# A change to a kernel

A Trainium2 kernel in raw Bass. Each change is traced through the code before it is run; then its result is given, and at the end why.

## The inputs

From the reference program:

~~~python
D_MODEL = 2048
BATCH = 1
SEQ = 256
DEPTH = 2
C_A = 512
H_B = 16
HEAD_DIM = 64
C_B = H_B * HEAD_DIM
C_C = 512
POOL_WINDOWS = (2, 4, 8, 16)
N_POOL_GROUPS = len(POOL_WINDOWS)
C_G = C_C // N_POOL_GROUPS
MIX_WIDTH = C_A + C_B + C_C
IN_WIDTH = 2 * C_A + 3 * C_B + C_C
CONV_WIDTH = 31
CONV_HALF = CONV_WIDTH // 2
DILATED_PATTERNS = ((128, 1), (512, 4), (2048, 16))
ATTN_BLOCK = 64
ROT_DIM = HEAD_DIM // 4
ROPE_THETA = 500000.0
FFN_HIDDEN = int(math.ceil((8 * D_MODEL / 3) / 256) * 256)
EPS = 1e-6
NEG = -1e30
DEPTH_2 = 1
D_MIX = D_MODEL
D_A = D_MIX // 4
D_B = D_MIX // 4
D_C = D_MIX // 4
D_D = D_MIX // 4
GDN_HEAD_DIM = 128
GDN_HEADS = D_A // GDN_HEAD_DIM
GDN_CONV = 4
GDN_CHUNK = 64
GDN_CHUNK_LOG2 = 6
LRU_BLOCKS = 8
LRU_BLOCK_DIM = D_B // LRU_BLOCKS
LRU_CONV = 4
LRU_C = 8.0
SGU_GROUPS = 4
SGU_GROUP_DIM = D_C // SGU_GROUPS
SGU_CHUNK = 128
SCONV_WIDTH = 3
D_FF = (D_MODEL * 11) // 4
FFN_CONV = 3
_drawn_inputs = setup_inputs
def setup_inputs(seed=0):
    out = dict(first_inputs(seed))
    for name, value in second_inputs(seed + 1).items():
        if name != "x":
            out[name + "_2"] = value
    return out
def setup_inputs(seed=0):
    import zlib
    import numpy as np
    out = dict(_drawn_inputs(seed))
    spreads = {}
    factors = {'conv_ln_b': 3.332,
     'gdn_norm_w_2': 4.47,
     'lru_conv_b_2': 8.0,
     'lru_ba_2': 200.0,
     'lru_bx_2': 64.0,
     'sgu_ln_w_2': 143.401,
     'sgu_ln_b_2': 200.0,
     'sgu_b_2': 95.551,
     'ffn_conv_b_2': 8.0,
     'lru_wa_2': 3.282}
    for name, (base, spread) in spreads.items():
        noise = np.random.default_rng([zlib.crc32(name.encode()), seed]).standard_normal(out[name].shape)
        drawn = base * np.exp(spread * noise) if base else spread * noise
        out[name] = __import__('jax').numpy.asarray(drawn.astype(out[name].dtype))
    for name, factor in factors.items():
        out[name] = (out[name] * factor).astype(out[name].dtype)
    return out
~~~

## The kernel

This version passes the check below. Parts that the changes do not touch are left out, as marked.

~~~python
from contextlib import ExitStack
import numpy as np
import concourse.bass as bass
from concourse import mybir
F32 = mybir.dt.float32
F32R = mybir.dt.float32r
ALU = mybir.AluOpType
ACT = mybir.ActivationFunctionType
AX = mybir.AxisListType.X
P = 128
S = 256
NT = S // P
D = 2048
KT = D // P
FF = 5632
FKT = FF // P
DEPTH = 2
EPS = 1e-6
NEG = -1e30
RING = 4
CHUNK = 512
UNIT = 1024
C_ID, C_ONE, C_CAUSAL, C_STRICT, C_CAUSAL_T, C_TRIL = (P * i for i in range(6))
C_ROPE = 6 * P
C_END = C_ROPE + 2 * NT * 8
K_BIAS = 0
K_INV = 2 * S
K_END = K_INV + 4 * S
# ... lines 29 to 54 left out
U_LAYER = U_IN1 + U_OUT + U_UP + U_DOWN
U_IN2 = 11 * 8
T_IN1, N_IN1, T_LAYER = 3, 6, 3 + 22
OUT_ORDER = [0, 1, 2, 3, 12, 13, 14, 15, 4, 5, 6, 7, 8, 9, 10, 11]
TAPS = 31
HEADS = 16
TURN_QK_BANK = [2, 6, 2, 4]
score_bank = lambda h: 2 if h < 8 else 4 + h % 2
SCORES_AT = [47 + 2 * h for h in range(8)] + [69 + h for h in range(8)]
TURN_AT = [s + 1 for s in SCORES_AT]
OUTPUT_AT = [s + 2 for s in SCORES_AT[:8]] + [72, 73, 73] + [74 + h for h in range(5)]
POOL_AT, POOL_RMS_AT = 40, 42
TURN_QK_AT = [44, 46, 64, 67]
CONV_FROM, MEAN_AT, VAR_AT, RMS_AT = 16, 59, 61, 63
SQUARES_AT = [65, 65, 75, 78]
# ... lines 70 to 72 left out
BA = 2048
OUT_ORDER2 = [4, 5, 6, 7, 8, 9, 10, 11, 0, 1, 2, 3, 12, 13, 14, 15]
GATES_SPLIT_AT, GATES_AT = 7, 9
LRU_CONV_AT, LRU_MIX_AT, LRU_A_AT, LRU_SCAN_AT, LRU_SQ_AT, LRU_RMS_AT = 8, 13, 14, 15, 17, 18
GCUM_AT, DECAY_AT, DECAY_T_AT, DECAY_EXP_AT, DECAY_MASK_AT = 19, 20, 21, 22, 23
CONV_AT, SILU_AT, L2_AT = (24, 32, 40), (28, 36, 44), (29, 37)
KK_AT, K_TURN_AT, KQ_AT, P_TURN_AT = 38, 39, 40, 41
POWER_AT, PRODUCT_AT = [42 + 2 * r for r in range(5)], [43 + 2 * r for r in range(5)]
V_TURN_AT, GATED_AT, WU_AT = 45, (47, 49, 51), 53
STATE_AT, CHUNK_AT = (0, 57, 60, 63), (55, 58, 61, 64)
GDN_SQ_AT, GDN_RMS_AT, GDN_TURN_AT, Z_AT = 65, 66, 67, 50
SGU_GELU_AT, SGU_MEAN_AT, SGU_NORM_AT, SGU_U_AT, SGU_W_AT, SGU_MIX_AT, SGU_RMS_AT, SGU_TURN_AT = 56, 57, 59, 68, 66, 69, 70, 72
SC_MUL_AT, SC_CONV_AT, SC_OUT_AT, SC_SQ_AT, SC_RMS_AT, SC_SPLIT_AT = 80, 81, 87, 88, 89, 90
def build(nc, a, out, stop=None):
    with ExitStack() as ctx:
        def sb(name, shape, dt=F32):
            return ctx.enter_context(nc.sbuf_tensor(name, shape, dt))
        def sem(name):
            return ctx.enter_context(nc.semaphore(name))
        x = sb("x", [P, NT, D])
        with nc.sbuf_tensor("XT", [P, KT, 2, S], F32R) as XT:
            pass
        XS = sb("XS", [P, KT * 2 * S])
        WS = sb("WS", [P, RING, UNIT])
        WH = sb("WH", [P, RING, UNIT], F32R)
        WL = sb("WL", [P, RING, UNIT], F32R)
        XL = sb("XL", [P, 4, S])
# ... lines 100 to 102 left out
        C = sb("C", [P, C_END])
        PR = sb("PR", [P, 512])
        ROWS = sb("ROWS", [P, 2, P])
        SM = sb("SM", [P, 164])
        w_bah = sb("w_bah", [P, KT, 8], F32R)
        w_bal = sb("w_bal", [P, KT, 8], F32R)
        with nc.sbuf_tensor("HT", [P, FKT, 2, S], F32R) as HT:
            pass
        SCR = sb("SCR", [P, FKT * 2 * S])
        PS = ctx.enter_context(nc.psum_tensor("PS", [P, 8, CHUNK], F32))
        def scr(at, *dims):
            n = int(np.prod(dims))
            v = SCR[:, at:at + n]
            if len(dims) == 2:
                v = v.rearrange("p (a b) -> p a b", a=dims[0])
            if len(dims) == 3:
                v = v.rearrange("p (a b c) -> p a b c", a=dims[0], b=dims[1])
            return v
# ... lines 121 to 125 left out
        HP = S + TAPS - 1
        hpad = scr(2048, 4, HP)
        acc = scr(3192, 4, S)
        UP = S + 16
# ... lines 130 to 135 left out
        KC = scr(19768, K_END)
# ... lines 137 to 149 left out
        LB = DEPTH
        TB, NB = LB * T_LAYER, LB * N_IN1
# ... lines 152 to 174 left out
        conv_j = C[:, C_ROPE:C_ROPE + 32].rearrange("p (k g n) -> p k g n", k=4, g=2)
# ... lines 176 to 199 left out
        GDN_CW, F_CW = 93, 141
        G_PRE, G_FFN, G_MIX, CONV_B, LN_G, LN_B, POOL_SC, CONV_W = 0, 16, 32, 48, 52, 56, 60, 64
# ... lines 202 to 235 left out
        s_zs, s_y2h, s_y2t, s_cj = (sem("s2_" + n) for n in "zs y2h y2t cj".split())
# ... lines 237 to 239 left out
            def load(q, i, src, width):
                sp.wait_ge(s_lo, 4 * q + i + 1)
                dst = WS[:, i % RING, :]
                if width:
                    dst = dst.rearrange("p (k n) -> p k n", n=width)
                sp.dma_start(dst, src).then_inc(s_stage[i % RING], 16)
            def chunk512(q, w, c):
                for i in range(8):
                    load(q, i, w[2 * i * P:(2 * i + 2) * P, c].rearrange("(k p) n -> p k n", p=P), CHUNK)
            def out_proj(q, w):
                for c in range(2):
                    for i, kt in enumerate(OUT_ORDER):
                        load(q, 16 * c + i, w[kt * P:(kt + 1) * P, c * 1024:(c + 1) * 1024], 0)
            def down_proj(q, w):
                for c in range(2):
                    with sp.Fori(0, FKT // 4) as r:
                        rows = w.rearrange("(r k p) n -> r k p n", k=4, p=P)
                        for i in range(4):
                            load(q + r + 11 * c, i, rows[r, i, :, c * 1024:(c + 1) * 1024], 0)
# ... lines 259 to 323 left out
            def root_of_sums(k):
                act.wait_ge(s_col, 4 * l + k + 1)
                act.activation(XL[:, 0, :], PS[:, 3, 0:S], ACT.Sqrt, scale=1.0 / 512, bias=epsc).then_inc(s_std, 1)
# ... lines 327 to 382 left out
        def ffn_act(act, splits, evac_low, q, l, ti):
            with act.Fori(0, 11) as j:
                qj = q + 4 * j
                splits(qj, 4, 12)
                evac_low(qj, 7, ti + 2 * j, 0)
                act.wait_ge(s_freeT, ti + 2 * j + 1)
                act.activation(f3(T1), f3(T1), ACT.Silu).then_inc(s_act, 1)
                splits(qj, 12, 20)
                evac_low(qj, 15, ti + 2 * j + 1, 4)
                act.wait_ge(s_h, 11 * l + j + 1)
                act.activation(HT[:, bass.ds(4 * j, 4), 0, :], f3(T3), ACT.Copy).then_inc(s_hh, 1)
        act_chain, dve_chain = [0], [0]
        def mixers2_act(act, u):
            def link(ins):
                act_chain[0] += 1
                ins.then_inc(s_ac, 1)
                act.wait_ge(s_ac, act_chain[0])
            def root_of_sums(k):
                act.wait_ge(s_csum, k)
                act.activation(XL[:, 0, :], PS[:, 6, 0:S], ACT.Sqrt, scale=1.0 / 512, bias=epsc).then_inc(s_crt, 1)
            def high(i0, src, g):
                for i in range(4):
                    act.activation(XT[:, OUT_ORDER2[i0 + i], 0, :], src[:, i, :], ACT.Copy, scale=g(i)).then_inc(s_y2h, 1)
# ... lines 406 to 455 left out
            if u in SILU_AT:
# ... lines 457 to 460 left out
                if k < 2:
                    act.wait_ge(s_qs, k + 1)
                    act.wait_ge(s_l2m if k else s_cn, 1)
                    act.activation(XL[:, :, :], y, ACT.Square).then_inc(s_l2s, 1)
            if u in L2_AT:
                k = L2_AT.index(u)
                act.wait_ge(s_l2m, k + 1)
                if k:
                    act.wait_ge(s_l2n, 1)
                act.activation(f3(T2), quad(2), ACT.Sqrt, scale=1.0 if k else 128.0, bias=epsc if k else epsc_q).then_inc(s_l2r, 1)
            if u in (K_TURN_AT, V_TURN_AT):
                k = int(u == V_TURN_AT)
# ... lines 473 to 530 left out
                                        accum_out=cs[:, t:t + 1]))
                act.activation(cr, cs, ACT.Sqrt, scale=1.0 / 512, bias=epsc).then_inc(s_groot, 1)
            if u == SGU_TURN_AT:
                act.wait_ge(s_gyt, 2)
                link(act.activation(sgu_yT, quad(6), ACT.Copy))
            if u == SC_OUT_AT:
                act.wait_ge(s_cn, 1)
                high(0, lru_xc, lambda i: col(G2_GRP + i))
                high(4, sgu_yT, lambda i: col(G2_GRP + 4 + i))
                high(8, gdn_yT, lambda i: col(G2_GDN))
            if u == SC_SQ_AT:
                act.wait_ge(s_sy, 1)
                act.activation(sqs, sc_b, ACT.Square).then_inc(s_csq, 1)
            if u == SC_RMS_AT:
                act.wait_ge(s_l2m, 2)
                root_of_sums(2)
            if u == SC_SPLIT_AT:
                act.wait_ge(s_cn, 2)
                high(12, sc_b, lambda i: col(G2_GRP + 8 + i))
        def ffn2_act(act, splits, evac_low, q):
            ti = TB
            splits(q, 4, 6)
            with act.Fori(0, 11) as j:
                qj = q + 4 * j
                for g, dst in ((0, T2), (1, T3)):
                    splits(qj, 6 + 8 * g, 12 + 8 * g)
                    evac_low(qj, 7 + 8 * g, ti + 2 * j + g, 4 * g)
                    act.wait_ge(s_freeT, ti + 2 * j + g + 1)
                    act.wait_ge(s_cj, j + 1)
                    for n in range(4):
                        ins = act.activation(f3(dst)[:, n, :], ffn_pad[:, n, 2:2 + S], ACT.Identity, scale=conv_j[:, 2, g, n:n + 1],
                                             bias=conv_j[:, 3, g, n:n + 1])
                    ins.then_inc(s_tap, 1)
                    splits(qj, 12 + 8 * g, 14 + 8 * g)
                    if g == 0:
                        act.wait_ge(s_fc, 2 * j + 1)
                        act.activation(f3(T2), f3(T2), ACT.Gelu_apprx_tanh).then_inc(s_act, 1)
                act.wait_ge(s_h, 11 * LB + j + 1)
                act.activation(HT[:, bass.ds(4 * j, 4), 0, :], f3(T3), ACT.Copy).then_inc(s_hh, 1)
        @block.scalar
        def _(act):
            def split(q, i):
                act.wait_ge(s_stage[i % RING], 16 * (q + i // RING + 1))
                act.wait_ge(s_pe, 4 * q + i + 1)
                act.activation(WH[:, i % RING, :], WS[:, i % RING, :], ACT.Copy).then_inc(s_hi, 1)
            def splits(q, i0, i1):
                for i in range(i0, i1):
                    split(q, i)
            def product_done(q, i):
                act.wait_ge(s_pe, 4 * q + i + 5)
            def evac_low(q, i, ti, base):
                product_done(q, i)
                act.wait_ge(s_freeT, ti)
                act.activation(XL[:, :, :], PS[:, base:base + 4, S:2 * S], ACT.Copy).then_inc(s_xl, 1)
            def norm_in(n, g, q):
                def root(t):
                    act.wait_ge(s_sst, 2 * n + t + 1)
                    act.activation(rms[:, t:t + 1], ss[:, t:t + 1], ACT.Sqrt, scale=1.0 / D, bias=epsc).then_inc(s_rms, 1)
                def scale_half(t):
                    act.wait_ge(s_rinv, 2 * n + t + 1)
                    act.activation(xs[:, t, 1024:2048], x[:, t, 1024:2048], ACT.Copy, scale=rinv[:, t:t + 1]).then_inc(s_xs2, 1)
                for t in range(NT):
                    for c in range(2):
                        if (t, c) == (1, 1):
                            root(0)
                        act.wait_ge(s_x, 4 * n + 2 * t + c + 1)
                        act.activation(junk[:, t, c * 1024:(c + 1) * 1024], x[:, t, c * 1024:(c + 1) * 1024], ACT.Square,
                                       accum_out=ssp[:, 2 * t + c:2 * t + c + 1]).then_inc(s_ss, 1)
                scale_half(0)
                root(1)
                scale_half(1)
                split(q, 3)
                for kt in range(KT):
                    if kt % 2 == 0:
                        act.wait_ge(s_tr, 8 * n + kt // 2 + 1)
                    act.activation(XT[:, kt, 0, :], PS[:, kt // 2, (kt % 2) * S:(kt % 2 + 1) * S], ACT.Copy,
                                   scale=col(g + kt)).then_inc(s_xh, 1)
            def load_post_weight(gname_row):
                for h in range(2):
                    act.dma_start(gbc[h][:, 0:1024], gname_row[:, h * 1024:(h + 1) * 1024].to_broadcast((P, 1024))).then_inc(s_gb, 16)
            def post_squares(m, c):
                for t in range(NT):
                    if t + c:
                        act.wait_ge(s_sf, 4 * m + 2 * c + t)
                    act.activation(XL[:, :, :].rearrange("p a b -> p (a b)"),
                                   PS[:, 4 * c + 2 * t:4 * c + 2 * t + 2, :].rearrange("p a b -> p (a b)"), ACT.Square,
                                   accum_out=ssf[:, 2 * c + t:2 * c + t + 1]).then_inc(s_sf, 1)
            def post_root(m):
                act.wait_ge(s_sfs, m + 1)
                act.activation(rmsf, ssf2, ACT.Sqrt, scale=1.0 / D, bias=epsc).then_inc(s_rf, 1)
            def y_high(kt, src, g):
                act.activation(XT[:, kt, 0, :], src, ACT.Copy, scale=g).then_inc(s_yh, 1)
            def wide_phase(q, m, n_units, first=4, last=False):
                for c in range(2):
                    splits(q, n_units * c + (4 if c else first), n_units * (c + 1) + (4, 0 if last else 3)[c])
                    product_done(q, n_units * c + n_units - 1)
                    post_squares(m, c)
                post_root(m)
# ... lines 629 to 631 left out
            with act.Fori(0, DEPTH) as l:
                q = l * (U_LAYER // 4)
                act.wait_ge(s_prt, 2 * l + 2)
                act.activation(PR[:, 0:64], PS[:, 0, 0:64], ACT.Copy).then_inc(s_par, 1)
                act.activation(PR[:, 64:64 + P], PS[:, 0, P:2 * P], ACT.Copy).then_inc(s_par, 1)
                act.wait_ge(s_par, 2 * l + 2)
                norm_in(2 * l, G_PRE, q)
# ... lines 639 to 641 left out
                for c in range(9):
# ... lines 643 to 646 left out
                    if c < 3:
                        evac_low(q, 8 * c + 7, ti + c, 4 * (c % 2))
                        if c == 1:
                            act.wait_ge(s_freeT, ti + 2)
                            act.activation(f3(T1), gT, ACT.Sigmoid).then_inc(s_sg, 1)
                    else:
                        n = c - 3
                        base = 4 * (c % 2)
                        dst = (q_nat, k_nat, v_nat)[n % 3]
                        half = n // 3
                        product_done(q, 8 * c + 7)
                        for t in range(NT):
                            ins = act.activation(dst[:, t, half * 512:(half + 1) * 512], PS[:, base + t, :], ACT.Copy,
                                                 scale=0.125 if n % 3 == 0 else 1.0)
                        ins.then_inc(s_freeN, 1)
                    if c == 3:
                        act.wait_ge(s_glu, l + 1)
                        load_post_weight(a["g_post_mix"][bass.ds(l, 1)])
                    if c == 8:
                        for i in range(8):
                            kt = OUT_ORDER[i]
                            act.wait_ge(s_ya if i < 4 else s_ycn, l + 1)
                            y_high(kt, (acc if i < 4 else ycT)[:, i % 4, :], col(G_MIX + kt))
                    mixers_act(act, l, 8 * c + 7)
                for u in range(U_IN1, U_IN1 + 8):
                    split(q, u + RING)
                    mixers_act(act, l, u)
                for i in range(8):
                    if i % 2 == 0:
                        act.wait_ge(s_ybt, 4 * l + i // 2 + 1)
                    y_high(4 + i, PS[:, 4 + i // 2, (i % 2) * S:(i % 2 + 1) * S], col(G_MIX + 4 + i))
                wide_phase(q + U_IN1 // 4, 2 * l, KT, 12)
                norm_in(2 * l + 1, G_FFN, q + (U_IN1 + U_OUT) // 4)
                ffn_act(act, splits, evac_low, q + (U_IN1 + U_OUT) // 4, l, ti + T_IN1)
                act.wait_ge(s_h, 11 * l + 11)
                load_post_weight(a["g_post_ffn"][bass.ds(l, 1)])
                wide_phase(q + (U_IN1 + U_OUT + U_UP) // 4, 2 * l + 1, FKT)
            a2 = lambda n: a[n + "_2"][0]
            act.wait_ge(s_prt2, 5)
            for r, (at, n) in enumerate(((0, 93), (GDN_CW, 48), (F_CW, 128), (F_CW + 128, 128), (F_CW + 256, 96))):
                act.activation(PR[:, at:at + n], PS[:, r // 4, (r % 4) * P:(r % 4) * P + n], ACT.Copy).then_inc(s_par2, 1)
            act.wait_ge(s_par2, 5)
            norm_in(2 * LB, G2_PRE, DEPTH * (U_LAYER // 4))
            act.dma_start(w_ba, a2("w_in")[:, BA:BA + 8].rearrange("(k p) n -> p k n", p=P)).then_inc(s_w2, 16)
            act.dma_start(a_log, a["gdn_a_log_2"].to_broadcast((P, 4))).then_inc(s_w2, 16)
# ... lines 692 to 700 left out
            for c, name in enumerate(IN2):
                for i in range(8):
                    split(q, 8 * c + i + RING)
                    if i < 7:
                        mixers2_act(act, 8 * c + i)
                product_done(q, 8 * c + 7)
                base = 4 * (c % 2)
                act.activation(dst2[name], PS[:, base:base + 2, :] if name in BY_TOKEN2 else quad(base), ACT.Copy).then_inc(s_freeN, 1)
                mixers2_act(act, 8 * c + 7)
            for u in range(U_IN2, U_IN2 + 8):
                split(q, u + RING)
                mixers2_act(act, u)
            q += U_IN2 // 4
            load_post_weight(a["post_mix_norm_2"])
            wide_phase(q, 2 * LB, KT, 12)
            norm_in(2 * LB + 1, G2_FFN, q + U_OUT // 4)
            q += U_OUT // 4
            ffn2_act(act, splits, evac_low, q)
            act.wait_ge(s_h, 11 * LB + 11)
            load_post_weight(a["post_ffn_norm_2"])
            q += U_UP // 4
            wide_phase(q, 2 * LB + 1, FKT, 6, last=True)
        def mixers_dve(dve, l, u):
            def scale_by_root(k, y, signal):
                dve.wait_ge(s_std, 3 * l + k + 1)
                dve.reciprocal(XL[:, 1, :], XL[:, 0, :]).then_inc(s_rstd, 1)
                dve.wait_ge(s_rstd, 3 * l + k + 1)
                dve.tensor_tensor(y, y, XL[:, 1:2, :].to_broadcast((P, 4, S)), ALU.mult).then_inc(signal, 1)
            for h in heads_at(SCORES_AT, u):
                if h == 0:
                    dve.wait_ge(s_kc, 32 * (l + 1))
                dve.wait_ge(s_S, 16 * l + h + 1)
                if h >= 2:
                    dve.wait_ge(s_p, 16 * l + h - 1)
                dve.scalar_tensor_tensor(out=neg_s[:, h % 2, :], in0=PS[:, score_bank(h), :], scalar=-1.0,
                                         in1=KC[:, K_BIAS:K_BIAS + 2 * S], op0=ALU.mult, op1=ALU.subtract).then_inc(s_sb, 1)
                dve.wait_ge(s_sb, 16 * l + h + 1)
                dve.tensor_reduce(neg_max[:, 2 * (h % 2):2 * (h % 2) + 2],
                                  neg_s[:, h % 2, :].rearrange("p (t k) -> p t k", t=NT), AX, ALU.min).then_inc(s_nm, 1)
            for h in heads_at(OUTPUT_AT, u):
                if h % 4 == 3:
                    g = h // 4
                    dve.wait_ge(s_o, 16 * l + h + 1)
                    dve.reciprocal(rden[:, 8 * g:8 * g + 8], den[:, 8 * g:8 * g + 8]).then_inc(s_rd, 1)
                    dve.wait_ge(s_rd, 4 * l + g + 1)
                    o = PS[:, 7, :].rearrange("p (h t e) -> p h t e", h=4, t=NT)
                    r = rden[:, 8 * g:8 * g + 8].rearrange("p (h t) -> p h t", t=NT)
                    dst = y_b[:, :, 256 * g:256 * g + 256].rearrange("p t (h e) -> p h t e", e=64)
                    dve.tensor_tensor(dst, o, r[:, :, :, None].to_broadcast((P, 4, NT, 64)), ALU.mult).then_inc(s_yb, 1)
            if u == POOL_RMS_AT:
                scale_by_root(0, ycT, s_ycn)
            if u == MEAN_AT:
                dve.wait_ge(s_cv, 4 * TAPS * (l + 1))
                dve.wait_ge(s_col, 4 * l + 2)
                for n in range(4):
                    ins = dve.scalar_tensor_tensor(out=acc[:, n, :], in0=PS[:, 3, 0:S], scalar=-1.0 / 512, in1=acc[:, n, :],
                                                   op0=ALU.mult, op1=ALU.add)
                ins.then_inc(s_lna, 1)
            if u == VAR_AT:
                dve.wait_ge(s_lna, 3 * l + 1)
                scale_by_root(1, acc, s_lna)
            if u == RMS_AT:
                scale_by_root(2, acc, s_ya)
            if u == SQUARES_AT[3]:
                dve.wait_ge(s_ssb, 8 * l + 8)
                dve.tensor_reduce(ssb, ssb4, AX, ALU.add).then_inc(s_sbs, 1)
                dve.wait_ge(s_rb, l + 1)
                dve.reciprocal(rinvb, rmsb).then_inc(s_rbi, 1)
                dve.wait_ge(s_rbi, l + 1)
                for t in range(NT):
                    dve.tensor_scalar(yb_n[:, t, :], y_b[:, t, :], rinvb[:, t:t + 1], None, ALU.mult).then_inc(s_ybn, 1)
        def ffn_dve(dve, splits, evac, q, l, ti):
            with dve.Fori(0, 11) as j:
                qj = q + 4 * j
                splits(qj, 4, 12)
                evac(ti + 2 * j, 0, f3(T1))
                splits(qj, 12, 20)
                evac(ti + 2 * j + 1, 4, f3(T2))
                dve.wait_ge(s_act, 11 * l + j + 1)
                dve.wait_ge(s_freeT, ti + 2 * j + 2)
                dve.tensor_tensor(f3(T3), f3(T1), f3(T2), ALU.mult).then_inc(s_h, 1)
                dve.wait_ge(s_hh, 11 * l + j + 1)
                dve.tensor_tensor(HT[:, bass.ds(4 * j, 4), 1, :], f3(T3), HT[:, bass.ds(4 * j, 4), 0, :].bitcast(F32),
                                  ALU.subtract).then_inc(s_ht, 1)
        def causal_taps(dve, dst, pad, tile0, tiles, w0, b0, signal, done, i0, i1):
            for i in range(i0, i1):
                j, tile = i // 4, tile0 + i % 4
                w = col(w0 + tiles * j + tile)
                if j == 0:
                    if b0 is None:
                        ins = dve.tensor_scalar(dst[:, tile, :], pad[:, tile, 0:S], w, None, ALU.mult)
                    else:
                        ins = dve.tensor_scalar(dst[:, tile, :], pad[:, tile, 0:S], w, col(b0 + tile), ALU.mult, ALU.add)
                else:
                    dve.wait_ge(signal, done + i - 3)
                    ins = dve.scalar_tensor_tensor(out=dst[:, tile, :], in0=pad[:, tile, j:j + S], scalar=w,
                                                   in1=dst[:, tile, :], op0=ALU.mult, op1=ALU.add)
                ins.then_inc(signal, 1)
        def mixers2_dve(dve, u):
            def link(ins):
                dve_chain[0] += 1
                ins.then_inc(s_dc, 1)
                dve.wait_ge(s_dc, dve_chain[0])
            def over_root(k, y, signal):
                dve.wait_ge(s_crt, k)
                link(dve.reciprocal(XL[:, 1, :], XL[:, 0, :]))
                dve.tensor_tensor(y, y, XL[:, 1:2, :].to_broadcast((P, 4, S)), ALU.mult).then_inc(signal, 1)
            def low(i0, src, g):
                for i in range(4):
                    kt = OUT_ORDER2[i0 + i]
                    dve.wait_ge(s_y2h, i0 + i + 1)
                    dve.scalar_tensor_tensor(out=XT[:, kt, 1, :], in0=src[:, i, :], scalar=g(i),
                                             in1=XT[:, kt, 0, :].bitcast(F32), op0=ALU.mult, op1=ALU.subtract).then_inc(s_y2t, 1)
# ... lines 814 to 816 left out
            if u == GATES_AT:
                dve.wait_ge(s_ba, 1)
                ba = PS[:, 7, 0:16].rearrange("p (t n) -> p t n", t=NT)
                link(dve.tensor_tensor(gate_in[:, 0:8].rearrange("p (t h) -> p t h", t=NT), ba[:, :, 4:8],
                                       dt_bias[:, None, :].to_broadcast((P, NT, 4)), ALU.add))
                dve.tensor_scalar(gate_in[:, 8:12], PR[:, L_LAM:L_LAM + 4], -1.0, None, ALU.mult).then_inc(s_gin, 1)
                dve.wait_ge(s_gin, 1)
                dve.wait_ge(s_gln, 3)
# ... lines 825 to 918 left out
            for n in range(4):
# ... lines 920 to 924 left out
                if n < 3 and u == CHUNK_AT[n]:
# ... lines 926 to 929 left out
                    for h in range(4):
                        if n == 0:
                            ins = dve.tensor_copy(state[:, h, :], PS[:, 6, h * P:(h + 1) * P])
                        else:
                            m = 4 * t + h
                            ins = dve.scalar_tensor_tensor(out=state[:, h, :], in0=state[:, h, :],
# ... lines 936 to 976 left out
                dve.wait_ge(s_groot, 2)
                link(dve.reciprocal(ci, cr))
                for t in range(NT):
                    dve.tensor_scalar(sgu_v[:, t, :], sgu_v[:, t, :], ci[:, t:t + 1], None, ALU.mult).then_inc(s_gyn, 1)
            if u == SC_MUL_AT:
                dve.wait_ge(s_freeN, NB + 10)
                link(dve.tensor_tensor(sc_pad[:, :, 2:2 + S], sc_pad[:, :, 2:2 + S], sc_c, ALU.mult))
            if SC_CONV_AT <= u < SC_CONV_AT + 3:
                k = u - SC_CONV_AT
                causal_taps(dve, sc_c, sc_pad, 0, 4, S_CW, None, s_scv, 0, 4 * k, 4 * k + 4)
            if u == SC_OUT_AT:
                low(0, lru_xc, lambda i: col(G2_GRP + i))
                dve.wait_ge(s_freeN, NB + 11)
                dve.wait_ge(s_scv, 12)
                dve.tensor_tensor(sc_b, sc_b, sc_c, ALU.mult).then_inc(s_sy, 1)
                low(4, sgu_yT, lambda i: col(G2_GRP + 4 + i))
                low(8, gdn_yT, lambda i: col(G2_GDN))
            if u == SC_RMS_AT:
                over_root(2, sc_b, s_cn)
            if u == SC_SPLIT_AT:
                low(12, sc_b, lambda i: col(G2_GRP + 8 + i))
        def ffn2_dve(dve, splits, evac, q):
            ti = TB
            dve.memset(ffn_pad[:, :, 0:2], 0.0)
            splits(q, 4, 6)
            with dve.Fori(0, 11) as j:
                qj = q + 4 * j
                for k in range(4):
                    for g in range(2):
                        ins = dve.tensor_copy(conv_j[:, k, g, :], PR[:, bass.ds(4 * j + (F_CW + 88 * k + 44 * g), 4)])
                ins.then_inc(s_cj, 1)
                for g, dst in ((0, T2), (1, T3)):
                    splits(qj, 6 + 8 * g, 12 + 8 * g)
                    evac(ti + 2 * j + g, 4 * g, ffn_pad[:, :, 2:2 + S])
                    dve.wait_ge(s_tap, 2 * j + g + 1)
                    for k in range(2):
                        if k:
                            dve.wait_ge(s_scv, 12 + 2 * j + g + 1)
                        for n in range(4):
                            ins = dve.scalar_tensor_tensor(out=f3(dst)[:, n, :], in0=ffn_pad[:, n, k:k + S],
                                                           scalar=conv_j[:, k, g, n:n + 1], in1=f3(dst)[:, n, :],
                                                           op0=ALU.mult, op1=ALU.add)
                        ins.then_inc(s_fc if k else s_scv, 1)
                        splits(qj, 12 + 8 * g + k, 13 + 8 * g + k)
                dve.wait_ge(s_act, 11 * LB + j + 1)
                dve.wait_ge(s_fc, 2 * j + 2)
                dve.tensor_tensor(f3(T3), f3(T3), f3(T2), ALU.mult).then_inc(s_h, 1)
                dve.wait_ge(s_hh, 11 * LB + j + 1)
                dve.tensor_tensor(HT[:, bass.ds(4 * j, 4), 1, :], f3(T3), HT[:, bass.ds(4 * j, 4), 0, :].bitcast(F32),
                                  ALU.subtract).then_inc(s_ht, 1)
        @block.vector
        def _(dve):
            def split(q, i):
                dve.wait_ge(s_hi, 4 * q + i + 1)
                dve.tensor_tensor(WL[:, i % RING, :], WS[:, i % RING, :], WH[:, i % RING, :].bitcast(F32),
                                  ALU.subtract).then_inc(s_lo, 1)
            def splits(q, i0, i1):
                for i in range(i0, i1):
                    split(q, i)
            def evac(ti, base, dst):
                dve.wait_ge(s_xl, ti + 1)
                dve.tensor_tensor(dst, PS[:, base:base + 4, 0:S], XL[:, :, :], ALU.add).then_inc(s_freeT, 1)
            def norm_in(n, g, q):
                for t in range(NT):
                    dve.wait_ge(s_ss, 4 * n + 2 * t + 2)
                    dve.tensor_tensor(ss[:, t:t + 1], ssp[:, 2 * t:2 * t + 1], ssp[:, 2 * t + 1:2 * t + 2], ALU.add).then_inc(s_sst, 1)
                    dve.wait_ge(s_rms, 2 * n + t + 1)
                    dve.reciprocal(rinv[:, t:t + 1], rms[:, t:t + 1]).then_inc(s_rinv, 1)
                    dve.wait_ge(s_rinv, 2 * n + t + 1)
                    dve.tensor_scalar(xs[:, t, 0:1024], x[:, t, 0:1024], rinv[:, t:t + 1], None, ALU.mult).then_inc(s_xs, 1)
                split(q, 3)
                for kt in range(KT):
                    dve.wait_ge(s_xh, 16 * n + 2 * (kt // 2) + 2)
                    dve.scalar_tensor_tensor(out=XT[:, kt, 1, :], in0=PS[:, kt // 2, (kt % 2) * S:(kt % 2 + 1) * S],
                                             scalar=col(g + kt), in1=XT[:, kt, 0, :].bitcast(F32), op0=ALU.mult,
                                             op1=ALU.subtract).then_inc(s_xt, 1)
            def post_weighted(down, m, c):
                tmp = post_tmp(down)
                dve.wait_ge(s_gb, 32 * (m + 1))
                for t in range(NT):
                    dve.wait_ge(s_sf, 4 * m + 2 * c + t + 1)
                    dve.tensor_tensor(tmp[:, c, t, :], flat(PS[:, 4 * c + 2 * t:4 * c + 2 * t + 2, :]), gbc[c][:, 0:1024],
                                      ALU.mult).then_inc(s_pn, 1)
            def post(down, m):
                tmp = post_tmp(down)
                dve.wait_ge(s_sf, 4 * m + 4)
                dve.tensor_tensor(ssf2, ssf[:, 0:2], ssf[:, 2:4], ALU.add).then_inc(s_sfs, 1)
                post_weighted(down, m, 1)
                dve.wait_ge(s_rf, m + 1)
                dve.reciprocal(rinvf, rmsf).then_inc(s_rfi, 1)
                dve.wait_ge(s_rfi, m + 1)
                dve.wait_ge(s_pn, 4 * m + 4)
                for t in range(NT):
                    for c in range(2):
                        v = x[:, t, c * 1024:(c + 1) * 1024]
                        dve.scalar_tensor_tensor(out=v, in0=tmp[:, c, t, :], scalar=rinvf[:, t:t + 1], in1=v,
                                                 op0=ALU.mult, op1=ALU.add).then_inc(s_x, 1)
            def conv(l, i0, i1):
                for i in range(i0, i1):
# ... lines 1076 to 1081 left out
                    if j == 0:
                        dve.tensor_scalar(acc[:, n, :], hpad[:, n, 0:S], w, col(CONV_B + n), ALU.mult, ALU.add).then_inc(s_cv, 1)
                    else:
                        dve.scalar_tensor_tensor(out=acc[:, n, :], in0=hpad[:, n, j:j + S], scalar=w, in1=acc[:, n, :],
                                                 op0=ALU.mult, op1=ALU.add).then_inc(s_cv, 1)
# ... lines 1087 to 1092 left out
            with dve.Fori(0, DEPTH) as l:
# ... lines 1094 to 1100 left out
                for c in range(9):
# ... lines 1102 to 1108 left out
                    if c < 3:
                        evac(ti + c, 4 * (c % 2), (aT, gT, upad[:, :, 8:8 + S])[c])
                    if c == 1:
                        dve.wait_ge(s_sg, l + 1)
                        dve.wait_ge(s_freeT, ti + 1)
                        dve.tensor_tensor(hpad[:, :, 15:15 + S], aT, f3(T1), ALU.mult).then_inc(s_glu, 1)
                    if c == 8:
                        for i in range(8):
                            kt = OUT_ORDER[i]
                            dve.wait_ge(s_yh, 16 * l + i + 1)
                            dve.scalar_tensor_tensor(out=XT[:, kt, 1, :], in0=(acc if i < 4 else ycT)[:, i % 4, :],
                                                     scalar=col(G_MIX + kt), in1=XT[:, kt, 0, :].bitcast(F32), op0=ALU.mult,
                                                     op1=ALU.subtract).then_inc(s_yt, 1)
# ... lines 1122 to 1135 left out
                norm_in(2 * l + 1, G_FFN, q + (U_IN1 + U_OUT) // 4)
                ffn_dve(dve, splits, evac, q + (U_IN1 + U_OUT) // 4, l, ti + T_IN1)
                q3 = q + (U_IN1 + U_OUT + U_UP) // 4
                splits(q3, 4, FKT + 4)
                post_weighted(True, 2 * l + 1, 0)
                splits(q3, FKT + 4, U_DOWN + 3)
                post(True, 2 * l + 1)
            dve.wait_ge(s_par2, 5)
            norm_in(2 * LB, G2_PRE, DEPTH * (U_LAYER // 4))
            dve.memset(wa_bd, 0.0).then_inc(s_bd, 1)
            dve.memset(wx_bd, 0.0).then_inc(s_bd, 1)
            dve.memset(epsc_q, 128 * EPS)
            dve.memset(onec, 1.0)
            for v in (qkv_pad[:, :, 0:3], sc_pad[:, :, 0:2], lru_pad[:, :, 0:3]):
                dve.memset(v, 0.0)
            q = DEPTH * (U_LAYER // 4)
            for u in range(U_IN2 + 8):
                mixers2_dve(dve, u)
                split(q, u + RING)
            q += U_IN2 // 4
            splits(q, 12, KT + 4)
            post_weighted(False, 2 * LB, 0)
            splits(q, KT + 4, U_OUT + 3)
            post(False, 2 * LB)
            norm_in(2 * LB + 1, G2_FFN, q + U_OUT // 4)
            q += U_OUT // 4
            ffn2_dve(dve, splits, evac, q)
            q += U_UP // 4
            splits(q, 6, FKT + 4)
            post_weighted(True, 2 * LB + 1, 0)
            splits(q, FKT + 4, U_DOWN)
            post(True, 2 * LB + 1)
        @block.gpsimd
        def _(pool):
            def rope_half(l, w, half, i):
                n = 3 * half + w
                pool.wait_ge(s_freeN, N_IN1 * l + n + 1)
                v = (q_nat, k_nat)[w][:, :, half * 512:(half + 1) * 512].rearrange("p t (h e) -> p t h e", e=64)
                t1, t2 = v[:, :, :, 0:8], v[:, :, :, 8:16]
                cos = C[:, C_ROPE:C_ROPE + 16].rearrange("p (t e) -> p t e", t=NT)[:, :, None, :].to_broadcast((P, NT, 8, 8))
                sin = C[:, C_ROPE + 16:C_ROPE + 32].rearrange("p (t e) -> p t e", t=NT)[:, :, None, :].to_broadcast((P, NT, 8, 8))
                r = [rope[:, k, :].rearrange("p (t h e) -> p t h e", t=NT, h=8) for k in range(4)]
                pool.wait_ge(s_roped, 8 * l + 2 * i)
                for k, (u, f) in enumerate(((t1, cos), (t2, sin), (t2, cos), (t1, sin))):
                    ins = pool.tensor_tensor(r[k], u, f, ALU.mult)
                ins.then_inc(s_rope, 1)
                pool.wait_ge(s_rope, 4 * l + i + 1)
                pool.tensor_tensor(t1, r[0], r[1], ALU.subtract).then_inc(s_roped, 1)
                pool.tensor_tensor(t2, r[2], r[3], ALU.add).then_inc(s_roped, 1)
            pool.wait_ge(s_const, 16)
            with pool.Fori(0, DEPTH) as l:
# ... lines 1187 to 1207 left out
                i = 0
                for half in range(2):
                    for w in range(2):
                        rope_half(l, w, half, i)
                        i += 1
        def mixers_pe(pe, mm, l, u):
            def column_sums(src):
                for n in range(4):
                    last = mm(PS[:, 3, 0:S], ones, src[:, n, :], n == 0, n == 3)
                last.then_inc(s_col, 1)
            if u == POOL_AT:
                pe.wait_ge(s_pool, 12 * (l + 1))
                pe.wait_ge(s_kc, 32 * (l + 1))
                for n in range(4):
                    last = mm(PS[:, 6 + n // 2, (n % 2) * S:(n % 2 + 1) * S], pw[:, n, :], pooled[:, n, :], True, True)
                last.then_inc(s_mix, 1)
            if u == POOL_RMS_AT:
# ... lines 1225 to 1236 left out
            if u in TURN_QK_AT:
                i = TURN_QK_AT.index(u)
                half, src = i // 2, (q_nat, k_nat)[i % 2]
                pe.wait_ge(s_roped, 8 * l + 2 * i + 2)
                if i in (0, 2):
# ... lines 1242 to 1248 left out
                for j in range(4):
                    for t in range(NT):
                        b = TURN_QK_BANK[i] + j // 2
                        last = pe.transpose(PS[:, b, (j % 2) * S + t * P:(j % 2) * S + (t + 1) * P],
                                            src[:, t, (4 * half + j) * P:(4 * half + j + 1) * P], ident)
                last.then_inc(s_qkt, 1)
            for h in heads_at(OUTPUT_AT, u):
# ... lines 1256 to 1286 left out
        def ffn_pe(pe, chunk_T, q, ti, xt):
            with pe.Fori(0, 11) as j:
                pe.wait_ge(s_freeT, ti + 2 * j - 1)
                chunk_T(q + 4 * j, 0, 0, xt)
                pe.wait_ge(s_freeT, ti + 2 * j)
                chunk_T(q + 4 * j + 2, 0, 4)
        def down_pe(pe, wide_units, q, l):
            for c in range(2):
                wide_units(q, FKT * c, HT, list(range(FKT)), c, 0, FKT, lambda i, kt: None if c else pe.wait_ge(s_ht, 11 * l + i // 4 + 1))
        def mixers2_pe(pe, mm, u):
            def column_sums(src):
                for n in range(4):
                    last = mm(PS[:, 6, 0:S], ones, src[:, n, :], n == 0, n == 3)
                last.then_inc(s_csum, 1)
            def each(bank, lhs, rhs, signal):
                for m in range(8):
                    last = mm(pair(bank)[:, m, :], lhs(m), rhs(m), True, True)
                last.then_inc(signal, 1)
# ... lines 1305 to 1328 left out
            if u == GCUM_AT:
                pe.wait_ge(s_g, 1)
                pe.wait_ge(s_crt, 1)
                mm(PS[:, 6, 0:8], ct, g_tok, True, True).then_inc(s_gcm, 1)
            if u == DECAY_AT:
                each(2, lambda m: g_tok[:, m:m + 1].to_broadcast((P, P)), lambda m: ct, s_grow)
# ... lines 1335 to 1349 left out
            if u in (K_TURN_AT, V_TURN_AT):
                k = int(u == V_TURN_AT)
                pe.wait_ge(s_pte if k else s_l2r, 3 if k else 2)
                if k:
                    pe.wait_ge(s_qs, 3)
# ... lines 1355 to 1365 left out
            if u in POWER_AT:
                r = POWER_AT.index(u)
                pe.wait_ge(s_pte, r + 1)
                pe.wait_ge(s_tt if r else s_att, r + 1)
                if r == 2:
                    pe.wait_ge(s_kvb, 2)
# ... lines 1372 to 1439 left out
        def _(pe):
            def unit_ready(q, i):
                pe.wait_ge(s_lo, 4 * q + i + 5)
            def mm(o, w, r, start, stop):
                return pe.matmul(o, w, r, start=start, stop=stop, skip_group_check=True)
# ... lines 1445 to 1459 left out
            def three(out_of, xt, tok, wh, wl, cols, first, final):
                hi, lo = xt[:, 0, tok], xt[:, 1, tok]
                for n in range(cols):
                    mm(out_of(n), hi, wh[:, n * CHUNK:(n + 1) * CHUNK], first, False)
                for n in range(cols):
                    mm(out_of(n), hi, wl[:, n * CHUNK:(n + 1) * CHUNK], False, False)
                for n in range(cols):
                    last = mm(out_of(n), lo, wh[:, n * CHUNK:(n + 1) * CHUNK], False, final)
                return last
# ... lines 1469 to 1498 left out
            def wide_units(q, i0, src, order, c, lo_, hi_, ready):
                for i in range(lo_, hi_):
                    unit_ready(q, i0 + i)
                    ready(i, order[i])
                    slot = (i0 + i) % RING
                    for t in range(NT):
                        last = three(lambda n: PS[:, 4 * c + 2 * t + n, :], src[:, order[i]], slice(t * P, (t + 1) * P),
                                     WH[:, slot, :], WL[:, slot, :], 2, i == 0, i == len(order) - 1)
                    last.then_inc(s_pe, 1)
                return last
            def norm_in(n):
                for t in range(NT):
                    pe.wait_ge(s_xs, 2 * n + t + 1)
                    for j in range(8):
                        if j == 4:
                            pe.wait_ge(s_xs2, 2 * n + t + 1)
                        for k in range(2):
                            kt = 2 * j + k
                            last = pe.transpose(PS[:, j, k * S + t * P:k * S + (t + 1) * P], xs[:, t, kt * P:(kt + 1) * P], ident)
                        if t == 1:
                            last.then_inc(s_tr, 1)
# ... lines 1520 to 1563 left out
            pe.wait_ge(s_rows2, 16 * 16)
            pe.wait_ge(s_pn, 8 * LB - 2)
            for r in range(5):
                pe.transpose(PS[:, r // 4, (r % 4) * P:(r % 4 + 1) * P], rows2[:, r, :], ident).then_inc(s_prt2, 1)
# ... lines 1568 to 1570 left out
            for c, name in enumerate(IN2):
                base = 4 * (c % 2)
                if c < 2:
                    pe.wait_ge(s_xt, 32 * LB + (4, 16)[c])
                else:
                    pe.wait_ge(s_freeN, NB + c - 1)
# ... lines 1577 to 1579 left out
                else:
                    chunk_T2(q, 8 * c, base, (lambda kt: pe.wait_ge(s_xt, 32 * LB + kt + 1)) if c == 0 else None, beside)
            q += U_IN2 // 4
            for i in range(KT):
# ... lines 1584 to 1588 left out
            wide_units(q, 16, XT, OUT_ORDER2, 1, 0, KT, lambda i, kt: None)
            pe.wait_ge(s_x, 8 * LB + 8)
            norm_in(2 * LB + 1)
            q += U_OUT // 4
# ... lines 1593 to 1599 left out
INPUTS = """x w_in conv_w conv_b conv_ln_g conv_ln_b pool_w pool_scale g_mix w_out g_pre_mix g_post_mix g_pre_ffn
# ... lines 1601 to 1604 left out
def kernel(**inputs):
    import concourse.bacc as bacc
    from concourse.bass_utils import run_bass_kernel_spmd
    nc = bacc.Bacc("TRN2", target_bir_lowering=False, num_devices=1)
    constants, key_constants = shape_constants()
    arrays = {f"in_{n}_dram": np.ascontiguousarray(inputs[n]) for n in INPUTS}
    arrays["in_constants_dram"] = constants
    arrays["in_key_constants_dram"] = key_constants
    a = {n[3:-5]: nc.dram_tensor(n, v.shape, F32, kind="ExternalInput").ap() for n, v in arrays.items()}
    out = nc.dram_tensor("out_dram", (1, S, D), F32, kind="ExternalOutput").ap()
    build(nc, a, out)
    return run_bass_kernel_spmd(nc, [arrays], core_ids=[0]).results[0]["out_dram"]
~~~

## The check

Each version is built for the chip and then run in the instruction-level simulator with its race detector on. The run must end, and the outputs must be finite and agree with the reference within bounds. A version can fail by a data race, a semaphore race, a deadlock, NaN or inf, wrong values, a read of memory that it has not written, or a refusal by the build. The simulator fills memory that was never written with NaN and refuses most reads of bytes that still belong to an earlier tile. The race detector takes semaphore waits and drains, with what follows from them, as order. Queue order serves between TensorE's matmuls and transposes, except in the row-tile case below; on another engine it does not order a compute instruction's write after an earlier compute instruction's read, whatever the distance. It also counts as data races, when nothing orders them, two engines on one PSUM bank and 32-partition quadrant, reads included; two matmuls from different row tiles of one tiling mode into one bank and quadrant; and two Pool instructions in which different Q7 cores both read or both write the same 16 partitions, the cores being counted from each operand's start partition. A wait on an engine's compute instruction covers its earlier compute instructions. Most reads of SBUF or PSUM bytes last written under another tensor's name are refused, padding included.

## Change 1, to the kernel above

~~~diff
--- before.py
+++ after.py
@@ -549,11 +549,11 @@
                 high(12, sc_b, lambda i: col(G2_GRP + 8 + i))
         def ffn2_act(act, splits, evac_low, q):
             ti = TB
-            splits(q, 4, 6)
+            splits(q, 4, 7)
             with act.Fori(0, 11) as j:
                 qj = q + 4 * j
                 for g, dst in ((0, T2), (1, T3)):
-                    splits(qj, 6 + 8 * g, 12 + 8 * g)
+                    splits(qj, 7 if g == 0 else 14, 12 + 8 * g)
                     evac_low(qj, 7 + 8 * g, ti + 2 * j + g, 4 * g)
                     act.wait_ge(s_freeT, ti + 2 * j + g + 1)
                     act.wait_ge(s_cj, j + 1)
@@ -561,7 +561,7 @@
                         ins = act.activation(f3(dst)[:, n, :], ffn_pad[:, n, 2:2 + S], ACT.Identity, scale=conv_j[:, 2, g, n:n + 1],
                                              bias=conv_j[:, 3, g, n:n + 1])
                     ins.then_inc(s_tap, 1)
-                    splits(qj, 12 + 8 * g, 14 + 8 * g)
+                    splits(qj, 12 + 8 * g, 14 + 9 * g)
                     if g == 0:
                         act.wait_ge(s_fc, 2 * j + 1)
                         act.activation(f3(T2), f3(T2), ACT.Gelu_apprx_tanh).then_inc(s_act, 1)
@@ -719,7 +719,7 @@
             act.wait_ge(s_h, 11 * LB + 11)
             load_post_weight(a["post_ffn_norm_2"])
             q += U_UP // 4
-            wide_phase(q, 2 * LB + 1, FKT, 6, last=True)
+            wide_phase(q, 2 * LB + 1, FKT, 7, last=True)
         def mixers_dve(dve, l, u):
             def scale_by_root(k, y, signal):
                 dve.wait_ge(s_std, 3 * l + k + 1)
@@ -995,18 +995,19 @@
                 over_root(2, sc_b, s_cn)
             if u == SC_SPLIT_AT:
                 low(12, sc_b, lambda i: col(G2_GRP + 8 + i))
-        def ffn2_dve(dve, splits, evac, q):
+        def ffn2_dve(dve, split, splits, evac, q):
             ti = TB
             dve.memset(ffn_pad[:, :, 0:2], 0.0)
-            splits(q, 4, 6)
+            splits(q, 4, 7)
             with dve.Fori(0, 11) as j:
                 qj = q + 4 * j
-                for k in range(4):
-                    for g in range(2):
-                        ins = dve.tensor_copy(conv_j[:, k, g, :], PR[:, bass.ds(4 * j + (F_CW + 88 * k + 44 * g), 4)])
-                ins.then_inc(s_cj, 1)
                 for g, dst in ((0, T2), (1, T3)):
-                    splits(qj, 6 + 8 * g, 12 + 8 * g)
+                    splits(qj, 7 if g == 0 else 14, 12 + 8 * g)
+                    if g == 0:
+                        for k in range(4):
+                            for half in range(2):
+                                ins = dve.tensor_copy(conv_j[:, k, half, :], PR[:, bass.ds(4 * j + (F_CW + 88 * k + 44 * half), 4)])
+                        ins.then_inc(s_cj, 1)
                     evac(ti + 2 * j + g, 4 * g, ffn_pad[:, :, 2:2 + S])
                     dve.wait_ge(s_tap, 2 * j + g + 1)
                     for k in range(2):
@@ -1021,6 +1022,7 @@
                 dve.wait_ge(s_act, 11 * LB + j + 1)
                 dve.wait_ge(s_fc, 2 * j + 2)
                 dve.tensor_tensor(f3(T3), f3(T3), f3(T2), ALU.mult).then_inc(s_h, 1)
+                split(qj, 22)
                 dve.wait_ge(s_hh, 11 * LB + j + 1)
                 dve.tensor_tensor(HT[:, bass.ds(4 * j, 4), 1, :], f3(T3), HT[:, bass.ds(4 * j, 4), 0, :].bitcast(F32),
                                   ALU.subtract).then_inc(s_ht, 1)
@@ -1159,9 +1161,9 @@
             post(False, 2 * LB)
             norm_in(2 * LB + 1, G2_FFN, q + U_OUT // 4)
             q += U_OUT // 4
-            ffn2_dve(dve, splits, evac, q)
+            ffn2_dve(dve, split, splits, evac, q)
             q += U_UP // 4
-            splits(q, 6, FKT + 4)
+            splits(q, 7, FKT + 4)
             post_weighted(True, 2 * LB + 1, 0)
             splits(q, FKT + 4, U_DOWN)
             post(True, 2 * LB + 1)
~~~

### Trace

1. Hunks in order.
 (a) `ffn2_act` prologue: `splits(q, 4, 7)`, one more weight split (WH slot 2; `s_hi`).
 (b) In the loop, the first split range becomes 7..11 for g=0 and 14..19 for g=1.
 (c) After the taps: `splits(qj, 12 + 8 * g, 14 + 9 * g)`, so 12..13 for g=0 and 20..22 for g=1.
 (d) ACT's last `wide_phase` starts at 7.
 (e) `ffn2_dve` takes `split`; its prologue becomes 4..6. The `conv_j` copies with `s_cj` move behind the g=0 splits, and the inner name becomes `half`.
 (f) `split(qj, 22)` comes between the `s_h` multiply and the `s_hh` wait (WL slot 2; `s_lo`).
 (g) The call passes `split`; the down-phase splits on DVE start at 7.

2. Numbering of splits on ACT. One trip advances `qj` by 4, which is 16 units, so unit 22 of trip j is unit 6 of trip j+1.
 - Prologue: 4, 5, 6.
 - Trip 0: 7..11, 12..13, 14..19, 20..22.
 - Trip 1: its 7 is trip 0's 23. No gap and no repeat.
 - Trip 5, offset 80: 87..102, following trip 4's last, 64+22 = 86.
 - Trip 10, offset 160: 167..182. The down phase starts at 176 (`q += U_UP // 4`, 11·16 units), so 182 is its unit 6, and `first` = 7 follows.
 Each index occurs once, in order, so the k-th `s_hi` increment still belongs to split k.

3. Numbering on DVE. Prologue 4..6. A trip runs 7..11, then 12 and 13 (from `splits(qj, 12 + 8 * g + k, 13 + 8 * g + k)`), 14..19, 20, 21, and the new 22. The last trip ends at 182, and `splits(q, 7, FKT + 4)` continues at 183. Both engines agree, and `s_lo` totals are unchanged.

4. What the split counts mean. `split` on ACT waits `s_pe` at 4q+i+1, while `product_done(q, i)` waits 4q+i+5 for unit i itself. So split i waits for unit i−4 to be finished. `unit_ready` waits `s_lo` at 4q+i+5, and `load` waits for 4q+i+1, the same offset of four: load i follows split i−4. Split 22 on ACT therefore needs load 22 and PE unit 18.

5. Question: does ACT's split 22 on an ordinary trip wait for something that only comes after it? Unit 18 is unit 2 of the next trip's g=0 chunk. Here PE waits for `s_freeT` at `ti + 2 * (j + 1) - 1` = ti+2j+1, which is trip j's g=0 `evac`, already passed since ACT itself waited for ti+2j+2 before the g=1 taps. Unit 18 also needs `s_lo` for split 18, which DVE performs in `splits(qj, 14, 20)` ahead of the g=1 `evac`. Load 22 needs that same split 18. Nothing there depends on `s_h`, `s_hh` or the later `s_ht`. The body of `chunk_T` is left out, but its printed preconditions hold, and units 16 and 17 of the same call were already required by splits 20 and 21.

6. Question: does the last trip differ? There unit 18 is down unit 2. `down_pe` waits `s_ht` at `11 * l + i // 4 + 1`; for i = 0, 1 and 2 that is one value, trip 0's `s_ht`, long reached by trip 10. Splits 20 and 21 already need down units 0 and 1, so any gate ahead of unit 0 is met at the same point as before. Down unit 4 would wait for trip 1's `s_ht`, also old. No cycle appears.

7. DVE at the new `split(qj, 22)`. It waits `s_hi` at 4qj+23, from ACT's split 22. ACT issues that before its wait on `s_h`, and before that needs `s_fc` 2j+1, `s_freeT`, `s_cj`, the g=1 `s_pe` and step 5's items. DVE has incremented `s_h` before blocking. Afterwards ACT passes `s_h`, copies HT, increments `s_hh`, and DVE resumes. `s_act`, which DVE waits on before the multiply, comes from ACT's g=0 part, whose Gelu waits on `s_fc` 2j+1. That ordering is acyclic.

8. Slot hazards of split 22. WH slot 2 was last read by unit 18's matmuls; ACT's `s_pe` wait covers it. WL slot 2 has the same reader, and DVE reaches it through `s_hi`, after ACT's `s_pe` wait. The WS slot is refilled only after `s_lo` of that split, which follows ACT's read too. The same reasoning covers the prologue's split 6: it needs unit 2 of the first chunk, fed by `s_xt` increments that DVE's `norm_in` issues earlier.

9. Neighbours of the new DVE split. The multiply writes T3, the split touches WS, WH and WL only, and the subtraction reading T3 still waits `s_hh`, which ACT raises only after `s_h`. The read-after-write is closed by a semaphore, one of the cures that the Trainium skill's VectorE page gives for one engine.

10. The moved `conv_j` copies. Could ACT now wait on `s_cj` for ever? DVE first needs `s_hi` for 7..11; ACT makes these before `evac_low` and the `s_cj` wait. DVE's copies stand before its own `evac`, which needs only `s_xl`. So trip 0 proceeds, as do later ones.

11. Overwrite of `conv_j` on trip j+1. ACT's readers of trip j finished at `s_tap` 2j+2, waited on by DVE. DVE's own scalar reads finished at `s_fc` 2j+2, also waited on before the multiply. The new readers: ACT waits `s_cj` j+1, whose increment sits on the last of eight copies and covers the others; DVE waits `s_tap`, which follows ACT's `s_cj` wait. Values: k and `half` index exactly as k and g did, and `half` leaves the outer `g` unharmed.

12. ffn_pad and T2. The g=1 `evac` overwrites ffn_pad after the g=0 second tap: ACT waits `s_fc` 2j+1, does the Gelu and then `evac_low`, whose `s_xl` DVE awaits. Next trip's T2 write by ACT follows its `s_h` wait. Neither chain moved.

13. Banks. Unit 18 writes the g=0 banks 0..3, also in the down phase (4·0+2t+n), while trip j's g=1 data sits in 4..7. Bank 0..3 readers ended with the g=0 `evac`. No operand is new in kind, and `split` is defined in the same vector block before the call.

14. Forecast. The riskiest new access is split 22 ahead of `s_hh`, on the last trip above all; it is closed by `down_pe` needing only trip 0's `s_ht` for units 0..3 and by split 18 preceding it. A pass is expected.

Verdict before the run: it passes the check (chance of passing: 94 in 100).

### Result

The version passed the check.

## Why change 1 passed

A near version deadlocked:

~~~text
DeadlockException: Deadlock detected!
simulate(): machine quiescent with 38 timeline(s) still parked — deadlock:
  core 0 I-14850: parked on SemWait { wait: SyncWait { sync_type: semaphore, id: 105, ant_name: Some("s_lo"), wait_mode: sem_ge_reg, wait_value: None, wait_reg: Some("PE_tmp_14847") }, receive_overhead_ns: 29 }
  core 
~~~

From that version to this one:

~~~diff
--- before.py
+++ after.py
@@ -1006,6 +1006,6 @@
                     if g == 0:
                         for k in range(4):
-                            for g in range(2):
-                                ins = dve.tensor_copy(conv_j[:, k, g, :], PR[:, bass.ds(4 * j + (F_CW + 88 * k + 44 * g), 4)])
+                            for half in range(2):
+                                ins = dve.tensor_copy(conv_j[:, k, half, :], PR[:, bass.ds(4 * j + (F_CW + 88 * k + 44 * half), 4)])
                         ins.then_inc(s_cj, 1)
                     evac(ti + 2 * j + g, 4 * g, ffn_pad[:, :, 2:2 + S])
~~~

The moved `conv_j` copies now sit inside `for g, dst in ((0, T2), (1, T3)):`, before lines that use `g`. What keeps this right is the inner name in `for half in range(2):`. A Python inner loop rebinds its variable in the enclosing scope, a fact of the code's language rather than of the chip.

In the near version the inner loop was `for g in range(2)`, so `g` was 1 after the copies in the first pass. `evac(ti + 2 * j + g, 4 * g, ...)` then waited for `s_xl` at `ti + 2j + 2`. ACT's g=0 `evac_low` had raised it only to `ti + 2j + 1`, and ACT was held at `s_freeT` `ti + 2j + 1`, which only that `evac` raises. DVE and ACT wait on each other; splits 12 and later never run, so PE lacks `s_lo`. The message shows only the PE park on `s_lo` before it is cut off; the `s_xl`/`s_freeT` pair is likely, from the code. Before the change the copies stood ahead of the outer loop, which set `g` afresh.

The early unit 22 also holds: it needs PE unit 18, gated by `s_freeT` `ti + 2j + 1`, and on the last trip by trip 0's `s_ht`.

The trace in hindsight. The forecast was right. Step 11 decided the matter that the near version got wrong: "`half` leaves the outer `g` unharmed". Steps 5 to 7 decided the early split; the counts of steps 2 and 3 recompute, with 182 as the last trip's unit 22 and 183 as the next split. Steps 5 and 8 lean on `chunk_T` and on the first chunk's code, whose bodies are left out; the printed waits were used and the run settles that doubt for the simulator. Step 10 could have traced what a reused `g` would do, but its order of `s_hi`, `s_cj` and `s_xl` holds.

To carry over. When a block with its own Python loop is moved inside another loop, check that its loop variables do not rebind a name which later lines in the outer body use for wait counts, banks or split indices.
